# A change to a kernel

A Trainium2 kernel in raw Bass. Each change is traced through the code before it is run; then its result is given, and at the end why.

## The inputs

From the reference program:

~~~python
D_MODEL = 1024
BATCH = 1
SEQ = 4096
DEPTH = 1
DEC_BATCH = 8
DEC_SEQ = 16
PAST_LEN = 1024
CHUNK = 64
PLE_DIM = 256
H_A = 8
DK = 64
DV = 64
W_A = H_A * DV
QKV_A = 2 * H_A * DK + H_A * DV
CONV_W = 4
H_B = 8
D_B = 64
W_B = H_B * D_B
LEFT_CHUNKS = 8
BAND_PAST = LEFT_CHUNKS * CHUNK
MAX_REL = 128
N_REL = 2 * MAX_REL + 1
D_MIX = W_A + W_B
SPLIT_SIZES = (QKV_A, H_A, H_A, W_A, W_B, W_B, W_B, W_B)
D_PROJ = sum(SPLIT_SIZES)
EPS = 1e-6
kernel_name = 'hybrid_gdn_chunkband_streaming_step'
_drawn_inputs = setup_inputs
def setup_inputs(seed: int = 0) -> dict:
    key = jax.random.key(seed)
    ks = jax.random.split(key, 24)
    f32 = jnp.float32
    def nrm(k, shape, s):
        return jax.random.normal(k, shape, f32) * s
    wc = min(BAND_PAST, PAST_LEN)
    dt = jnp.exp(jax.random.uniform(ks[12], (DEPTH, H_A), f32, math.log(1e-3), math.log(1e-1)))
    return {
        'x_prompt': nrm(ks[0], (BATCH, SEQ, D_MODEL), 1.0),
        'x_sample': nrm(ks[1], (DEC_BATCH, DEC_SEQ, D_MODEL), 1.0),
        'state_conv': nrm(ks[2], (DEPTH, DEC_BATCH, CONV_W - 1, QKV_A), 1.0),
        'state_gdn': nrm(ks[3], (DEPTH, DEC_BATCH, H_A, DK, DV), 0.3),
        'cache_k': nrm(ks[4], (DEPTH, DEC_BATCH, wc, H_B, D_B), 1.0),
        'cache_v': nrm(ks[5], (DEPTH, DEC_BATCH, wc, H_B, D_B), 1.0),
        'p_prompt': nrm(ks[6], (DEPTH, BATCH, SEQ, PLE_DIM), 1.0),
        'p_sample': nrm(ks[7], (DEPTH, DEC_BATCH, DEC_SEQ, PLE_DIM), 1.0),
        'ln_g': 1.0 + nrm(ks[8], (DEPTH, D_MODEL), 0.05),
        'w_in': nrm(ks[9], (DEPTH, D_MODEL, D_PROJ), D_MODEL ** -0.5),
        'conv_w': nrm(ks[10], (DEPTH, CONV_W, QKV_A), CONV_W ** -0.5),
        'a_log': jnp.log(jax.random.uniform(ks[11], (DEPTH, H_A), f32, 1.0, 16.0)),
        'dt_bias': dt + jnp.log(-jnp.expm1(-dt)),
        'gdn_norm_g': 1.0 + nrm(ks[13], (DEPTH, DV), 0.05),
        'q_norm_g': 1.0 + nrm(ks[14], (DEPTH, D_B), 0.05),
        'k_norm_g': 1.0 + nrm(ks[15], (DEPTH, D_B), 0.05),
        'rel_bias': nrm(ks[16], (DEPTH, H_B, N_REL), 0.5),
        'w_out': nrm(ks[17], (DEPTH, D_MIX, D_MODEL), D_MIX ** -0.5),
        'w_ple_proj': nrm(ks[18], (DEPTH, PLE_DIM, D_MODEL), PLE_DIM ** -0.5),
        'ple_norm_g': 1.0 + nrm(ks[19], (DEPTH, D_MODEL), 0.05),
        'w_ple_gate': nrm(ks[20], (DEPTH, D_MODEL, D_MODEL), D_MODEL ** -0.5),
    }
def setup_inputs(seed=0):
    import zlib
    import numpy as np
    out = dict(_drawn_inputs(seed))
    spreads = {}
    factors = {'cache_k': 2.782,
     'gdn_norm_g': 3.034,
     'q_norm_g': 8.0,
     'rel_bias': 5.279,
     'ple_norm_g': 3.501}
    for name, (base, spread) in spreads.items():
        noise = np.random.default_rng([zlib.crc32(name.encode()), seed]).standard_normal(out[name].shape)
        drawn = base * np.exp(spread * noise) if base else spread * noise
        out[name] = jnp.asarray(drawn.astype(out[name].dtype))
    for name, factor in factors.items():
        out[name] = (out[name] * factor).astype(out[name].dtype)
    return out
~~~

## The kernel

This version passes the check below. Parts that the changes do not touch are left out, as marked.

~~~python
from contextlib import ExitStack
import concourse.bass as bass
import numpy as np
from concourse import mybir
F32 = mybir.dt.float32
F32R = mybir.dt.float32r
ACT = mybir.ActivationFunctionType
ALU = mybir.AluOpType
AX = mybir.AxisListType
P = 128
EPS = 1e-6
class Phase:
# ... lines 13 to 15 left out
    def sb(self, name, shape, dt=F32):
        return self.stack.enter_context(self.nc.sbuf_tensor(name, shape, dt))
    def ps(self, name, shape, dt=F32):
        return self.stack.enter_context(self.nc.psum_tensor(name, shape, dt))
    def sem(self, name):
        self.sems.append(self.nc.alloc_semaphore(name=name))
        return self.sems[-1]
    def end(self):
# ... lines 24 to 28 left out
    for sem, value in regs:
        if not isinstance(value, int) or value > 0:
            eng.wait_ge(sem, value)
def after_none(eng, sem, value):
    if not isinstance(value, int) or value > 0:
        eng.wait_ge(sem, value)
# ... lines 35 to 53 left out
def project_a(nc, d, s):
    D, KT, QKV = s.D, s.D // P, s.QKV
# ... lines 56 to 59 left out
    with ExitStack() as stack:
        ph = Phase(nc, stack)
# ... lines 62 to 72 left out
        ident = ph.sb("a_ident", [P, P])
# ... lines 74 to 183 left out
        def _(e):
# ... lines 185 to 192 left out
            def scale(t, a):
# ... lines 194 to 364 left out
def project_b(nc, d, s):
    D, KT = s.D, s.D // P
    TILES = s.SEQ // P
    W = s.HB * s.DB
    SEG = 5
    ZA, Q, K, V, ZB = range(SEG)
    FIRST = s.QKV + 2 * s.HA
    H, DB = s.HB, s.DB
    with ExitStack() as stack:
        ph = Phase(nc, stack)
# ... lines 375 to 390 left out
        ident = ph.sb("b_ident", [P, P])
# ... lines 392 to 479 left out
        def _(e):
# ... lines 481 to 485 left out
            def scale(t, a):
# ... lines 487 to 609 left out
def sample_conv(nc, d, s):
    G, TAPS, HALO = s.QKV // P, s.CONVW, s.CONVW - 1
    NS, TS = s.DECB, s.DECT
    R = NS * HALO
    BANK = 512
    with ExitStack() as stack:
        ph = Phase(nc, stack)
        xs = ph.sb("c_xs", [P, G, NS, HALO + TS])
        fresh = ph.sb("c_fresh", [P, G, P])
        last = ph.sb("c_last", [P, G, HALO])
# ... lines 620 to 625 left out
        ident = ph.sb("c_ident", [P, P])
# ... lines 627 to 703 left out
class Tile:
    def __init__(self, t, b, n, m=3):
        self.t, self.b, self.n, self.m = t, b, n, m
    def plus(self, k):
        return Tile(self.t + k, (self.b + k) % self.m, self.n + (self.b + k) // self.m, self.m)
    def next(self):
        return self.plus(1)
    def prev(self):
        return self.plus(-1)
    def first(self):
        return isinstance(self.t, int) and self.t == 0
# ... lines 715 to 723 left out
def delta(nc, d, s):
    NT = s.SEQ // P
    H, C = s.HA, s.DV
    PAIRS, GH = H // 2, H // 2
    W = H * C
# ... lines 729 to 738 left out
    with ExitStack() as stack:
        ph = Phase(nc, stack)
# ... lines 741 to 743 left out
        ident = ph.sb("d_ident", [P, P])
# ... lines 745 to 764 left out
        KT = three("KT", [P, PAIRS, P])
        QT = three("QT", [P, PAIRS, P])
# ... lines 767 to 862 left out
        def _(sp):
# ... lines 864 to 889 left out
            for e in range(2):
                half = slice(e * C, (e + 1) * C)
# ... lines 892 to 955 left out
        def _(e):
# ... lines 957 to 985 left out
            def values(a):
                for n in range(2):
                    e.wait_ge(t_v, 2 * a.t + n + 1)
                    x = ps_m[n][:, :].rearrange("p (a m) -> p a m", a=2)
                    y = vn[:, n * W // 2:(n + 1) * W // 2].rearrange("p (a e c) -> p a e c", a=2, e=2)
                    for h in range(2):
                        e.activation(y[:, :, h, :], x[:, :, h * (P + C):h * (P + C) + C], ACT.Copy).then_inc(s_vn, 1)
# ... lines 993 to 1027 left out
        def _(pe):
            pe.wait_ge(filled, 2)
            pe.wait_ge(cleared, 4)
            def rows(a, free):
# ... lines 1032 to 1039 left out
                nc.tensor.transpose(ps_m[3][:, 0:2 * H], ab[a.b][:, :], ident[0:2 * H, 0:2 * H]).then_inc(t_rows, 1)
# ... lines 1041 to 1096 left out
            def keys_state(a, pre):
                if pre:
                    pe.wait_ge(v_gb, a.t + 3)
                else:
                    pe.wait_ge(v_c, 4 * NT)
# ... lines 1102 to 1156 left out
        def _(v):
            v.memset(right[:, :, :, :], 0.0).then_inc(cleared, 1)
            for b in range(3):
                v.memset(S[b][:, :, :], 0.0).then_inc(cleared, 1)
                v.sem_inc(stored[b], 16)
            v.wait_ge(cleared, 4)
            for x, n in ((v_state, 2), (v_oq, 1), (v_o, 4), (v_out, 3)):
                v.sem_inc(x, n)
# ... lines 1165 to 1180 left out
            def beta_keys(a):
# ... lines 1182 to 1186 left out
                v.tensor_copy(right[C:, :, 3, :], QT[a.b][C:, :, :]).then_inc(v_qt, 1)
# ... lines 1188 to 1223 left out
            def state(a):
                old, new = S[(a.b + 2) % 3], S[a.b]
                v.wait_ge(v_state, 2 * a.t + 2)
                for e in range(2):
                    half = slice(e * C, (e + 1) * C)
                    v.tensor_tensor(sgt[half, :, :], old[half, :, half],
                                    gt[a.b][half, e::2].unsqueeze(2).to_broadcast([C, PAIRS, C]), ALU.mult).then_inc(v_sgt, 1)
                v.wait_ge(v_sgt, 2 * (a.t + 1))
                v.wait_ge(t_ds, a.t + 1)
                for e in range(2):
                    half = slice(e * C, (e + 1) * C)
                    x = ps_m[1][:, :].rearrange("p (a n) -> p a n", a=PAIRS)
                    v.tensor_tensor(new[half, :, half], sgt[half, :, :], x[half, :, half], ALU.add).then_inc(v_state, 1)
# ... lines 1237 to 1294 left out
def delta_sample(nc, d, s):
    H, C = s.HA, s.DV
    PAIRS, GH = H // 2, H // 2
    W = H * C
    NS, TS = s.DECB, s.DECT
# ... lines 1300 to 1315 left out
    with ExitStack() as stack:
        ph = Phase(nc, stack)
        masks = ph.sb("e_masks", [P, M_OWN + 1, P])
        ident = ph.sb("e_ident", [P, P])
# ... lines 1320 to 1332 left out
        KT, QT, KS, QS = (ph.sb(f"e_{k}", [P, PAIRS, P]) for k in ("KT", "QT", "KS", "QS"))
# ... lines 1334 to 1341 left out
        ps = [ph.ps(f"e_ps{i}", [P, 512]) for i in range(8)]
# ... lines 1343 to 1370 left out
        def _(sp):
            at = slice(s.SEQ, s.SEQ + P)
            sp.dma_start(conv_T[:, :, :], d.qkvT[:, at].rearrange("(g p) t -> p g t", p=P)).then_inc(conv_in, 16)
            with nc.allow_non_contiguous_dma(reason="a row of decays and betas per token, once"):
                sp.dma_start(gb[:, 0:H], d.gcT[:, at].rearrange("h t -> t h")).then_inc(loaded, 16)
                sp.dma_start(gb[:, H:], d.betaT[:, at].rearrange("h t -> t h")).then_inc(loaded, 16)
                for b in range(NS):
                    end = s.SEQ + (b + 1) * TS - 1
                    sp.dma_start(g_end[b * TS:(b + 1) * TS, :], d.gcT[:, end].partition_broadcast(TS)).then_inc(loaded, 16)
# ... lines 1380 to 1419 left out
        def _(pe):
# ... lines 1421 to 1438 left out
            for p, bank in enumerate((0, 1, 2, 6)):
                nc.tensor.matmul(ps[bank][:, :], KT[:, p, :], right[:, p, :, :], start=True, stop=True).then_inc(t_ok, 1)
# ... lines 1441 to 1487 left out
        def _(e):
            for n, name in enumerate("qk"):
# ... lines 1490 to 1492 left out
            e.activation(eg[:, :], gb[:, 0:H], ACT.Exp).then_inc(s_ok, 1)
            e.activation(gt[:, :, :], gcB[:, :, TS - 1::TS], ACT.Exp).then_inc(s_ok, 1)
            for_v(e, "td")
            e.activation(et[:, :], td[:, :], ACT.Exp).then_inc(s_ok, 1)
            for_g(e, "right 0")
            for_t(e, "K^T")
            e.activation(KT[:, :, :], pairs(ps[3][:, :]), ACT.Copy).then_inc(s_ok, 1)
            for_t(e, "bK^T")
            for h in range(2):
                half = slice(h * C, (h + 1) * C)
                e.activation(right[half, :, h, :], pairs(ps[4][:, :])[half], ACT.Copy).then_inc(s_ok, 1)
            for_t(e, "Q^T")
            e.activation(QT[:, :, :], pairs(ps[5][:, :]), ACT.Copy).then_inc(s_ok, 1)
            for h in range(2):
                half = slice(h * C, (h + 1) * C)
                e.activation(right[half, :, 2 + h, :], pairs(ps[5][:, :])[half], ACT.Copy).then_inc(s_ok, 1)
            for_g(e, "dd")
            e.activation(DT[:, :, :], dd[:, :, :], ACT.Exp).then_inc(s_ok, 1)
            def group(x, g):
                return x[:, g * GH:(g + 1) * GH, :]
            for g in range(2):
                for_t(e, f"T {g}")
                e.activation(group(T, g), pairs(ps[3 + g][:, :]), ACT.Copy).then_inc(s_ok, 1)
            for lv in range(NL):
                for g in range(2):
# ... lines 1518 to 1520 left out
                    e.activation(group(P1, g), pairs(ps[(5, 7)[g]][:, :]), ACT.Copy).then_inc(s_ok, 1)
            for_t(e, "KS^T")
            e.activation(KS[:, :, :], pairs(ps[3][:, :]), ACT.Copy).then_inc(s_ok, 1)
            for_t(e, "QS^T")
            e.activation(QS[:, :, :], pairs(ps[4][:, :]), ACT.Copy).then_inc(s_ok, 1)
            for n in range(2):
                for_t(e, f"V {n}")
                x = ps[n][:, :].rearrange("p (a m) -> p a m", a=2)
                y = vn[:, n * W // 2:(n + 1) * W // 2].rearrange("p (a e c) -> p a e c", a=2, e=2)
                for h in range(2):
                    e.activation(y[:, :, h, :], x[:, :, h * (P + C):h * (P + C) + C], ACT.Copy).then_inc(s_ok, 1)
# ... lines 1532 to 1534 left out
        def _(v):
            for n, name in enumerate("qk"):
# ... lines 1537 to 1546 left out
            v.tensor_tensor(dd[:, :, :], gcB[:, :, :], gb[:, 0:H].unsqueeze(2).to_broadcast([P, H, P]), ALU.subtract)\
# ... lines 1548 to 1552 left out
            for p, bank in enumerate((0, 1, 2, 6)):
                for_t(v, f"products {p}")
                v.tensor_tensor(NQ[:, p, :, :].rearrange("p (x e) n -> p x e n", x=2),
                                ps[bank][:, :].rearrange("p (x e n) -> p x e n", x=2, e=2),
                                DT[:, 2 * p:2 * p + 2, :].unsqueeze(1).to_broadcast([P, 2, 2, P]), ALU.mult).then_inc(v_ok, 1)
# ... lines 1558 to 1560 left out
            v.tensor_tensor(TT[:, :, :], base[:, :, :], masks[:, M_EYE:M_EYE + 1, :].to_broadcast([P, H, P]), ALU.add)\
# ... lines 1562 to 1576 left out
            for_s(v, "V 1 1")
# ... lines 1578 to 1582 left out
            for e in range(2):
                half = slice(e * C, (e + 1) * C)
                v.tensor_tensor(sgt[half, :, :].rearrange("k (p b) c -> k p b c", p=PAIRS), S[half, :, :, half],
                                gt[half, e::2, :].unsqueeze(3).to_broadcast([C, PAIRS, NS, C]), ALU.mult).then_inc(v_ok, 1)
# ... lines 1587 to 1598 left out
            for n in range(HALVES):
# ... lines 1600 to 1602 left out
                for e in range(2):
                    half = slice(e * C, (e + 1) * C)
                    v.tensor_tensor(S_new[half, p, b:b + HS, :], sgt[half, p * NS + b:p * NS + b + HS, :], x[half, :, half],
# ... lines 1606 to 1611 left out
def rel_table(nc, d, s):
    H, N = s.HB, s.NREL
    with ExitStack() as stack:
        ph = Phase(nc, stack)
# ... lines 1616 to 1625 left out
        def _(v):
            v.wait_ge(loaded, 16)
            v.tensor_copy(ext[:, N:], ext[:, N - 1:N].to_broadcast([H, s.EXT - N])).then_inc(filled, 1)
def reversal(eng, tile, filled):
    eng.memset(tile[:, :], 0.0).then_inc(filled, 1)
    eng.wait_ge(filled, 3)
    eng.affine_select(out=tile[:, :], in_=tile[:, :], compare_op=ALU.not_equal, fill=1.0, base=1 - P,
                      pattern=[[1, P]], channel_multiplier=1).then_inc(filled, 1)
def attend(nc, d, s):
    NT = s.SEQ // P
    H, C = s.HB, s.DB
    PAIRS, W = H // 2, H * C
    BACK = s.BAND // P
    KEYS = s.BAND + P
    NK = BACK + 1
    ROOT = float(C) ** 0.5
    Q0 = W
    CHUNK = 2 * P
    with ExitStack() as stack:
        ph = Phase(nc, stack)
        KT = ph.sb("f_KT", [P, PAIRS, s.SEQ])
        V = ph.sb("f_V", [P, NT, W])
        bias = ph.sb("f_bias", [P, H, KEYS])
        qk = [ph.sb(f"f_qk{i}", [P, 2 * W]) for i in range(2)]
# ... lines 1650 to 1657 stand in the diff
        o = ph.sb("f_o", [P, W])
        out = [ph.sb(f"f_out{i}", [P, W]) for i in range(2)]
        far = ph.sb("f_far", [P, H])
        ident = ph.sb("f_ident", [P, P])
        anti = ph.sb("f_anti", [P, P])
        near = [prob[i][:, 0:512].rearrange("p (h n) -> p h n", h=4) for i in range(2)]
# ... lines 1664 to 1684 stand in the diff
        stored = [ph.sem(f"f_stored{i}") for i in range(2)]
        kv_out = ph.sem("f_kv_out")
        def pipeline(iteration):
            for t in range(NT):
                iteration(Tile(t, t % 2, t // 2, 2))
        def within(a, ahead):
            return a.t + ahead < NT
# ... lines 1692 to 1703 stand in the diff
        @block.sync
        def _(sp):
            with nc.allow_non_contiguous_dma(reason="one bias per head, once"):
                sp.dma_start(far[:, :], d.rel[:, s.NREL - 1].partition_broadcast(P)).then_inc(consts, 16)
            for i in range(4):
                g, first = i % 2, (P + 1, 1)[i // 2]
                near_rows = bass.AP(tensor=d.rel_ext.tensor, offset=g * 4 * s.EXT + first, ap=[[1, P], [s.EXT, 4], [1, P]])
                sp.dma_start(near[i], near_rows).then_inc(consts, 16)
            def load(a):
                at = slice(a.t * P, (a.t + 1) * P)
                sp.dma_start(qk[a.b][:, :], d.rows_b[at, Q0:Q0 + 2 * W]).then_inc(qk_in[a.b], 16)
                sp.dma_start(V[:, a.t, :], d.rows_b[at, Q0 + 2 * W:Q0 + 3 * W]).then_inc(v_in[a.b], 16)
            load(Tile(0, 0, 0, 2))
            load(Tile(1, 1, 0, 2))
            keep = slice(s.SEQ - s.BAND, s.SEQ)
            sp.dma_start(d.k_p, d.rows_b[keep, Q0 + W:Q0 + 2 * W]).then_inc(kv_out, 16)
            sp.dma_start(d.v_p, d.rows_b[keep, Q0 + 2 * W:Q0 + 3 * W]).then_inc(kv_out, 16)
            def store(a):
                sp.wait_ge(out_ok, a.t + 1)
# ... lines 1723 to 1730 stand in the diff
                if not a.first():
                    store(a.prev())
            pipeline(iteration)
            store(Tile(NT - 1, 1, NT // 2 - 1, 2))
            sp.wait_ge(kv_out, 32)
            for b in range(2):
                sp.wait_ge(stored[b], 16 * (1 + NT // 2))
        @block.gpsimd
        def _(g):
            identity(g, ident, filled)
            reversal(g, anti, filled)
            g.wait_ge(bias_ok, 5)
            g.memset(bias[C:, :, 0:C], -BIG).then_inc(masked, 1)
            g.wait_ge(masked, 1)
            g.memset(bias[0:C, :, KEYS - C:], -BIG).then_inc(masked, 1)
        @block.scalar
        def _(e):
# ... lines 1748 to 1818 stand in the diff
                    pe.wait_ge(kT_ok, a.t + 1)
                after_none(pe, neg_ok, heads_before(a, 2 * pair))
                first, n = keys(a)
                for at in range(0, n * P, CHUNK):
                    end = min(at + CHUNK, n * P)
                    for e in range(2):
                        rows = slice(e * C, (e + 1) * C)
                        last = nc.tensor.matmul(score[e][:, at:end], QT[a.b][rows, pair, :],
                                                KT[rows, pair, first * P + at:first * P + end], start=True, stop=True)
                        if end == n * P:
                            last.then_inc(score_ps, 1)
# ... lines 1830 to 1949 stand in the diff
            v.wait_ge(bias_ok, 5)
            negated(first, 0)
            negated(first, 1)
            pipeline(iteration)
            finish(Tile(NT - 1, 1, NT // 2 - 1, 2))
def attend_sample(nc, d, s):
    NS, TS = s.DECB, s.DECT
    H, C = s.HB, s.DB
    PAIRS, W = H // 2, H * C
    KT, KEYS = s.BAND // P, s.BAND + TS
    MAX_REL = (s.NREL - 1) // 2
    ROOT = float(C) ** 0.5
    Q0 = W
    assert H * TS == P and NS % 2 == 0
    with ExitStack() as stack:
        ph = Phase(nc, stack)
        rows = ph.sb("g_rows", [P, 2 * W])
        QT = ph.sb("g_QT", [P, PAIRS, P])
        newT = ph.sb("g_newT", [P, PAIRS, P])
        v_new = ph.sb("g_v_new", [TS, NS, W])
# ... lines 1970 to 1975 left out
        kT = ph.sb("g_kT", [P, PAIRS, KEYS])
        bias = ph.sb("g_bias", [P, KEYS])
        nearA = ph.sb("g_nearA", [P, P])
        nearB = ph.sb("g_nearB", [TS, P])
        neg, prob = ph.sb("g_neg", [P, KEYS]), ph.sb("g_prob", [P, KEYS])
        probT = ph.sb("g_probT", [P, KT, P])
        prob_new = ph.sb("g_prob_new", [TS, P])
        low, total, inv = (ph.sb(f"g_{x}", [P, 1]) for x in ("low", "total", "inv"))
# ... lines 1984 to 1987 left out
        ident, anti = ph.sb("g_ident", [P, P]), ph.sb("g_anti", [P, P])
        ps_k = [ph.ps(f"g_ps_k{i}", [P, 512]) for i in range(2)]
        score = ph.ps("g_score", [P, 1024])
        turn = ph.ps("g_turn", [P, 1024])
        psO = ph.ps("g_psO", [P, W])
# ... lines 1993 to 2001 left out
        score_ps, neg_ok, prob_ok, turn_ps = (ph.sem(f"g_{x}") for x in ("score_ps", "neg_ok", "prob_ok", "turn_ps"))
        probT_ok, new_ok, o_ps, inv_ok = (ph.sem(f"g_{x}") for x in ("probT_ok", "new_ok", "o_ps", "inv_ok"))
        own_ok, om_ok, c_ps, out_ok = (ph.sem(f"g_{x}") for x in ("own_ok", "om_ok", "c_ps", "out_ok"))
# ... lines 2005 to 2014 left out
        def within(a, ahead):
            return not isinstance(a.t, int) or a.t + ahead < NS
        HALF = KEYS // 2
# ... lines 2018 to 2021 left out
        def _(sp):
            fresh = slice(s.SEQ, s.SEQ + P)
# ... lines 2024 to 2045 left out
            def iteration(a):
                if within(a, 2):
                    sp.wait_ge(kT_ps, PAIRS * (a.t + 1))
                    load_k(a.plus(2))
                    sp.wait_ge(o_ps, a.t + 1)
                    load_v(a.plus(2))
            pipeline(sp, iteration)
            sp.wait_ge(out_ok, NS)
# ... lines 2054 to 2056 left out
        def _(g):
            identity(g, ident, filled)
# ... lines 2059 to 2062 left out
        def _(e):
            def front(a):
                for i in range(PAIRS // 2):
                    e.wait_ge(kT_ps, PAIRS * a.t + 2 * i + 1)
                    after_none(e, score_ps, a.t)
                    e.activation(kT[:, 2 * i, 0:s.BAND], ps_k[0][:, :], ACT.Copy).then_inc(kT_even, 1)
                e.wait_ge(neg_ok, a.t + 1)
                after_none(e, turn_ps, a.t)
                after_none(e, inv_ok, a.t)
                e.activation(prob[:, :], neg[:, :], ACT.Exp, scale=-1.0, bias=low[:, :], accum_out=total[:, :])\
                    .then_inc(prob_ok, 1)
            def iteration(a):
                e.wait_ge(turn_ps, a.t + 1)
                after_none(e, o_ps, a.t)
                e.activation(probT[:, :, :], turn[:, 0:KT * P].rearrange("p (k n) -> p k n", k=KT), ACT.Copy)\
                    .then_inc(probT_ok, 1)
                if within(a, 1):
                    front(a.plus(1))
# ... lines 2081 to 2083 left out
        def _(pe):
            pe.wait_ge(filled, 4)
            pe.wait_ge(consts, CONSTS)
            for n, bank in ((0, ps_k[0]), (1, ps_k[1])):
                for p in range(PAIRS):
                    at = slice(n * W + p * P, n * W + (p + 1) * P)
                    last = nc.tensor.transpose(bank[:, p * P:(p + 1) * P], rows[:, at], ident[:, :])
                last.then_inc(start_ps, 1)
            nc.tensor.matmul(psO[:, 0:P], nearA[:, :], anti[:, :], start=True, stop=True).then_inc(start_ps, 1)
            nc.tensor.matmul(psO[:, P:P + TS], nearB[:, :], anti[0:TS, P - TS:], start=True, stop=True).then_inc(start_ps, 1)
            pe.wait_ge(start_ok, 6)
            def front(a):
                def keys(p):
                    if p >= 2 or not a.first():
                        done = (PAIRS // 2) * a.t + p // 2
                        pe.wait_ge((kT_even, kT_odd)[p % 2], done)
                    if p == 0:
                        pe.wait_ge(k_in[a.b], 16 * (a.n + 1))
                    for j in range(KT):
                        last = nc.tensor.transpose(ps_k[p % 2][:, j * P:(j + 1) * P], k[a.b][:, j, p * P:(p + 1) * P],
                                                   ident[:, :])
                    last.then_inc(kT_ps, 1)
                def scores(p):
                    pe.wait_ge((kT_even, kT_odd)[p % 2], (PAIRS // 2) * a.t + p // 2 + 1)
                    if p == 0:
                        pe.wait_ge(qb_ok, 2 * (a.t + 1))
                        pe.wait_ge(kn_ok, a.t + 1)
                        after_none(pe, neg_ok, a.t)
                    q, first, last = QB[a.b][:, p * P:(p + 1) * P], p == 0, p == PAIRS - 1
                    for n in range(2):
                        mm = nc.tensor.matmul(halves(score[:, :], 512)[:, n, 0:HALF], q, halves(kT[:, p, :], HALF)[:, n, :],
# ... lines 2115 to 2122 left out
            def turn_prob(a):
                pe.wait_ge(prob_ok, a.t + 1)
                after_none(pe, probT_ok, a.t)
                after_none(pe, new_ok, a.t)
                for j in range(KT):
                    nc.tensor.transpose(turn[:, j * P:(j + 1) * P], prob[:, j * P:(j + 1) * P], ident[:, :])
                nc.tensor.transpose(turn[0:TS, KT * P:(KT + 1) * P], prob[:, KT * P:], ident[:, :]).then_inc(turn_ps, 1)
            def values(a):
                pe.wait_ge(probT_ok, a.t + 1)
                pe.wait_ge(new_ok, a.t + 1)
                pe.wait_ge(v_in[a.b], 16 * (a.n + 1))
                after_none(pe, om_ok, a.t)
                for j in range(KT):
                    nc.tensor.matmul(psO[:, :], probT[:, j, :], v_[a.b][:, j, :], start=j == 0, stop=False)
                nc.tensor.matmul(psO[:, :], prob_new[:, :], v_new[:, a.t, :], start=False, stop=True).then_inc(o_ps, 1)
# ... lines 2138 to 2152 left out
        def _(v):
            v.wait_ge(filled, 4)
            v.tensor_reduce(fold[:, :], ident[:, :].rearrange("p (h q) -> p q h", h=H), AX.X, ALU.add).then_inc(start_ok, 1)
# ... lines 2156 to 2160 left out
            v.tensor_scalar(bias[:, KEYS - P:], psO[:, 0:P], ROOT, None, ALU.mult).then_inc(start_ok, 1)
            v.tensor_scalar(bias[:, KEYS - P - TS:KEYS - P], psO[:, P:P + TS], ROOT, None, ALU.mult).then_inc(start_ok, 1)
            v.wait_ge(start_ok, 5)
            far = KEYS - P - TS
            v.tensor_copy(bias[:, 0:far], bias[:, far:far + 1].to_broadcast([P, far])).then_inc(start_ok, 1)
            v.wait_ge(start_ok, 6)
            v.wait_ge(cleared, 2)
            def front(a):
                after_none(v, score_ps, a.t - 1)
                for e in range(2):
                    half = slice(e * C, (e + 1) * C)
                    x = QB[a.b][half, :].rearrange("p (a n) -> p a n", a=PAIRS)[:, :, e * TS:(e + 1) * TS]
                    v.tensor_copy(x, QT[half, :, bass.ds(a.t * TS, TS)]).then_inc(qb_ok, 1)
# ... lines 2174 to 2178 left out
                waits_apart(v, (start_ok, 6), [(score_ps, a.t + 1), (prob_ok, a.t)])
# ... lines 2180 to 2182 left out
            def gate(a):
                v.wait_ge(c_ps, a.t + 1)
                v.tensor_tensor(out[:, a.t, :], psC[0:TS, :], zb[:, a.t, :], ALU.mult).then_inc(out_ok, 1)
            def iteration(a):
                v.wait_ge(prob_ok, a.t + 1)
                v.reciprocal(inv[:, :], total[:, :]).then_inc(inv_ok, 1)
                v.wait_ge(inv_ok, a.t + 1)
                v.tensor_scalar(own_inv[:, :], own[:, :], inv[:, :], None, ALU.mult).then_inc(own_ok, 1)
                v.wait_ge(turn_ps, a.t + 1)
                after_none(v, o_ps, a.t)
                v.tensor_copy(prob_new[:, :], turn[0:TS, KT * P:(KT + 1) * P]).then_inc(new_ok, 1)
# ... lines 2194 to 2197 left out
                v.wait_ge(o_ps, a.t + 1)
                v.wait_ge(own_ok, a.t + 1)
                after_none(v, c_ps, a.t)
                v.tensor_tensor(om[:, :].rearrange("p (h c) -> p h c", h=H), psO[:, :].rearrange("p (h c) -> p h c", h=H),
                                own_inv[:, :].unsqueeze(2).to_broadcast([P, H, C]), ALU.mult).then_inc(om_ok, 1)
# ... lines 2203 to 2205 left out
def combine(nc, d, s):
    D, KT = s.D, s.D // P
# ... lines 2208 to 2216 left out
    with ExitStack() as stack:
        ph = Phase(nc, stack)
# ... lines 2219 to 2236 left out
        ident = ph.sb("h_ident", [P, P])
# ... lines 2238 to 2265 left out
        def half(n):
            return slice(n * BANK, (n + 1) * BANK)
# ... lines 2268 to 2274 left out
        def within(a, ahead):
            return not isinstance(a.t, int) or a.t + ahead < TILES
# ... lines 2277 to 2329 left out
        def _(sc):
            def split_weight(k):
                weight_hi(sc, k, stages, parts_hi, w_in, w_hi_ok)
            def split_m(a):
                sc.wait_ge(mT_ps, a.t + 1)
                sc.activation(mT_hi[:, :, :], psT[:, :].rearrange("p (k n) -> p k n", k=MT), ACT.Copy).then_inc(m_hi, 1)
# ... lines 2336 to 2341 left out
            def iteration(a):
                sc.wait_ge(hT_ps, a.t + 1)
                sc.activation(hT_hi[:, :, :], psT[:, :].rearrange("p (k n) -> p k n", k=KT), ACT.Copy).then_inc(h_hi, 1)
                sc.wait_ge(pT_ps, a.t + 1)
                sc.activation(pT_hi[:, :, :], psE[:, 0:s.PLE].rearrange("p (k n) -> p k n", k=PT), ACT.Copy).then_inc(p_hi, 1)
# ... lines 2347 to 2352 left out
                for n in range(HALVES):
# ... lines 2354 to 2356 left out
                    sc.activation(sig[:, half(n)], psG[:, half(n)], ACT.Sigmoid).then_inc(sig_ok, 1)
# ... lines 2358 to 2414 left out
        def _(v):
            for b in range(2):
                v.sem_inc(stored[b], 16)
            v.sem_inc(e_ok, HALVES)
# ... lines 2419 to 2421 left out
            def low(lo, hi, ps, there, done, a):
# ... lines 2423 to 2428 left out
            def residual(a):
# ... lines 2430 to 2432 left out
                for n in range(HALVES):
                    v.wait_ge(h_ps, HALVES * a.t + n + 1)
                    v.tensor_tensor(h[a.b][:, half(n)], psH[:, half(n)], x[:, half(n)], ALU.add).then_inc(h_ok, 1)
# ... lines 2436 to 2442 left out
            def iteration(a):
# ... lines 2444 to 2455 left out
                for n in range(HALVES):
                    v.wait_ge(sig_ok, HALVES * a.t + n + 1)
                    v.wait_ge(e_ok, HALVES * (a.t + 1) + n + 1)
                    v.tensor_tensor(e[:, half(n)], sig[:, half(n)], e[:, half(n)], ALU.mult).then_inc(ge_ok, 1)
                v.wait_ge(stored[a.b], 16 * (a.n + 1))
                for n in range(HALVES):
                    v.wait_ge(ge_ok, HALVES * a.t + n + 1)
                    v.tensor_tensor(y[a.b][:, half(n)], e[:, half(n)], h[a.b][:, half(n)], ALU.add).then_inc(y_ok, 1)
# ... lines 2464 to 2536 left out
~~~

## The check

Each version is built for the chip and then run in the instruction-level simulator with its race detector on. The run must end, and the outputs must be finite and agree with the reference within bounds. A version can fail by a data race, a semaphore race, a deadlock, NaN or inf, wrong values, a read of memory that it has not written, or a refusal by the build. The simulator fills memory that was never written with NaN and refuses most reads of bytes that still belong to an earlier tile.

## Change 1, to the kernel above

~~~diff
--- before.py
+++ after.py
@@ -1650,8 +1650,9 @@
         zb = [ph.sb(f"f_zb{i}", [P, W]) for i in range(2)]
         QT = [ph.sb(f"f_QT{i}", [P, PAIRS, P]) for i in range(2)]
         neg = [ph.sb(f"f_neg{i}", [P, KEYS]) for i in range(2)]
-        prob = [ph.sb(f"f_prob{i}", [P, KEYS]) for i in range(2)]
-        probT = [ph.sb(f"f_probT{i}", [P, NK, P]) for i in range(2)]
+        prob = [ph.sb(f"f_prob{i}", [P, KEYS]) for i in range(4)]
+        probT = [ph.sb(f"f_probT{i}", [P, NK, P]) for i in range(4)]
+        oT = ph.sb("f_oT", [P, PAIRS, P])
         low = [ph.sb(f"f_low{i}", [P, H]) for i in range(2)]
         total = [ph.sb(f"f_total{i}", [P, H]) for i in range(2)]
         inv = [ph.sb(f"f_inv{i}", [P, H]) for i in range(2)]
@@ -1664,21 +1665,23 @@
         near += [probT[i][:, 0:4, :] for i in range(2)]
         score = [ph.ps(f"f_score{i}", [P, 1024]) for i in range(2)]
         turn = ph.ps("f_turn", [P, 1024])
-        psO = ph.ps("f_psO", [P, 1024])
+        psO = ph.ps("f_psO", [P, PAIRS * P])
+        psR = ph.ps("f_psR", [P, W])
         consts, filled = ph.sem("f_consts"), ph.sem("f_filled")
         near_ps, bias_ok, masked = ph.sem("f_near_ps"), ph.sem("f_bias_ok"), ph.sem("f_masked")
         qk_in = [ph.sem(f"f_qk_in{i}") for i in range(2)]
         v_in = [ph.sem(f"f_v_in{i}") for i in range(2)]
         z_in = [ph.sem(f"f_z_in{i}") for i in range(2)]
-        qkT_ps = ph.sem("f_qkT_ps")
+        k_ps, q_ps = ph.sem("f_k_ps"), ph.sem("f_q_ps")
         qT_ok = ph.sem("f_qT_ok")
         kT_ok = ph.sem("f_kT_ok")
         score_ps = ph.sem("f_score_ps")
         neg_ok = ph.sem("f_neg_ok")
         prob_ok = ph.sem("f_prob_ok")
         turn_ps = ph.sem("f_turn_ps")
-        probT_ok = ph.sem("f_probT_ok")
+        even_ok, odd_ok = ph.sem("f_even_ok"), ph.sem("f_odd_ok")
         o_ps = ph.sem("f_o_ps")
+        oT_ok, back_ps = ph.sem("f_oT_ok"), ph.sem("f_back_ps")
         inv_ok = ph.sem("f_inv_ok")
         o_ok = ph.sem("f_o_ok")
         out_ok = ph.sem("f_out_ok")
@@ -1692,12 +1695,8 @@
         def keys(a):
             back = min(a.t, BACK)
             return a.t - back, back + 1
-        def slot(a, h):
-            if h < 0:
-                return None if a.first() else (a.prev(), h + H)
-            if h < H:
-                return a, h
-            return (a.plus(1), h - H) if within(a, 1) else None
+        def pairs_before(a, p):
+            return PAIRS * a.t + p
         def heads_before(a, h):
             return H * a.t + h
         block = stack.enter_context(nc.Block())
@@ -1723,8 +1722,8 @@
                 sp.dma_start(d.mixed[slice(a.t * P, (a.t + 1) * P), W:2 * W], out[a.b][:, :]).then_inc(stored[a.b], 16)
             def iteration(a):
                 if within(a, 2):
-                    sp.wait_ge(qkT_ps, a.t + 1)
-                    sp.wait_ge(o_ps, heads_before(a, 1))
+                    sp.wait_ge(q_ps, a.t + 1)
+                    sp.wait_ge(o_ps, pairs_before(a, 1))
                     load(a.plus(2))
                 after_none(sp, out_ok, a.t - 1)
                 sp.dma_start(zb[a.b][:, :], d.rows_b[slice(a.t * P, (a.t + 1) * P), Q0 + 3 * W:Q0 + 4 * W]).then_inc(z_in[a.b], 16)
@@ -1748,71 +1747,72 @@
             def probabilities(a, h):
                 g = heads_before(a, h)
                 e.wait_ge(neg_ok, g + 1)
-                after_none(e, turn_ps, g - 1)
+                after_none(e, turn_ps, g - 3)
                 if h == 0:
-                    e.wait_ge(inv_ok, 2 * a.t + 2)
+                    after_none(e, inv_ok, a.t - 1)
                 n = keys(a)[1] * P
-                e.activation(prob[h % 2][:, 0:n], neg[h % 2][:, 0:n], ACT.Exp, scale=-1.0, bias=low[a.b][:, h:h + 1],
+                e.activation(prob[h % 4][:, 0:n], neg[h % 2][:, 0:n], ACT.Exp, scale=-1.0, bias=low[a.b][:, h:h + 1],
                              accum_out=total[a.b][:, h:h + 1]).then_inc(prob_ok, 1)
             def take_k(a):
-                e.wait_ge(qkT_ps, a.t + 1)
-                e.activation(KT[:, :, slice(a.t * P, (a.t + 1) * P)], turn[:, 0:PAIRS * P].rearrange("p (a m) -> p a m", a=PAIRS),
+                e.wait_ge(k_ps, a.t + 1)
+                e.activation(KT[:, :, slice(a.t * P, (a.t + 1) * P)], psR[:, :].rearrange("p (a m) -> p a m", a=PAIRS),
                              ACT.Copy).then_inc(kT_ok, 1)
             def transposed(a, h):
                 g = heads_before(a, h)
                 e.wait_ge(turn_ps, g + 1)
-                after_none(e, o_ps, g - 1)
+                after_none(e, o_ps, g // 2 - 1)
                 n = keys(a)[1]
-                e.activation(probT[h % 2][:, 0:n, :], turn[:, 0:n * P].rearrange("p (k n) -> p k n", k=n), ACT.Copy)\
-                    .then_inc(probT_ok, 1)
+                e.activation(probT[h % 4][:, 0:n, :], turn[:, 0:n * P].rearrange("p (k n) -> p k n", k=n), ACT.Copy)\
+                    .then_inc(even_ok, 1)
+            def take_o(a):
+                e.wait_ge(o_ps, pairs_before(a, PAIRS))
+                after_none(e, back_ps, a.t)
+                e.activation(oT[:, :, :], psO[:, :].rearrange("p (a n) -> p a n", a=PAIRS), ACT.Copy).then_inc(oT_ok, 1)
             def iteration(a):
-                def exp(h):
-                    if at := slot(a, h):
-                        probabilities(*at)
-                def copy(h):
-                    if at := slot(a, h):
-                        transposed(*at)
-                exp(2)
-                copy(1)
-                exp(3)
-                copy(2)
-                exp(4)
-                copy(3)
-                exp(5)
+                transposed(a, 0)
+                probabilities(a, 2)
+                if not a.first():
+                    take_o(a.prev())
+                probabilities(a, 3)
+                transposed(a, 2)
+                probabilities(a, 4)
+                probabilities(a, 5)
                 if within(a, 1):
                     take_k(a.plus(1))
-                copy(4)
-                exp(6)
-                copy(5)
-                exp(7)
-                copy(6)
-                exp(8)
-                copy(7)
-                exp(9)
-                copy(8)
+                transposed(a, 4)
+                probabilities(a, 6)
+                probabilities(a, 7)
+                transposed(a, 6)
+                if within(a, 1):
+                    probabilities(a.plus(1), 0)
+                    probabilities(a.plus(1), 1)
             first = Tile(0, 0, 0, 2)
             take_k(first)
             e.wait_ge(bias_ok, 5)
             probabilities(first, 0)
-            transposed(first, 0)
             probabilities(first, 1)
             pipeline(iteration)
+            take_o(Tile(NT - 1, 1, NT // 2 - 1, 2))
         @block.tensor
         def _(pe):
             pe.wait_ge(filled, 4)
             pe.wait_ge(consts, 16 * 5)
-            for i, bank in enumerate((score[0][:, 0:512], score[1][:, 0:512], turn[:, 0:512], psO[:, 0:512])):
+            for i, bank in enumerate((score[0][:, 0:512], score[1][:, 0:512], turn[:, 0:512], psO[:, :])):
                 for h in range(4):
                     last = nc.tensor.matmul(bank[:, h * P:(h + 1) * P], near[i][:, h, :], anti[:, :], start=True, stop=True)
                 last.then_inc(near_ps, 1)
             pe.wait_ge(bias_ok, 5)
-            def turn_qk(a):
+            def turn_k(a):
                 pe.wait_ge(qk_in[a.b], 16 * (a.n + 1))
-                for n, first in ((0, W), (1, 0)):
-                    for p in range(PAIRS):
-                        last = nc.tensor.transpose(turn[:, (n * PAIRS + p) * P:(n * PAIRS + p + 1) * P],
-                                                   qk[a.b][:, first + p * P:first + (p + 1) * P], ident[:, :])
-                last.then_inc(qkT_ps, 1)
+                after_none(pe, o_ok, a.t - 1)
+                for p in range(PAIRS):
+                    last = nc.tensor.transpose(psR[:, p * P:(p + 1) * P], qk[a.b][:, W + p * P:W + (p + 1) * P], ident[:, :])
+                last.then_inc(k_ps, 1)
+            def turn_q(a):
+                pe.wait_ge(kT_ok, a.t + 1)
+                for p in range(PAIRS):
+                    last = nc.tensor.transpose(psR[:, p * P:(p + 1) * P], qk[a.b][:, p * P:(p + 1) * P], ident[:, :])
+                last.then_inc(q_ps, 1)
             def scores(a, pair):
                 if pair == 0:
                     pe.wait_ge(qT_ok, a.t + 1)
@@ -1830,120 +1830,120 @@
             def turn_prob(a, h):
                 g = heads_before(a, h)
                 pe.wait_ge(prob_ok, g + 1)
-                after_none(pe, probT_ok, g)
-                if h == H // 2 and within(a, 1):
-                    pe.wait_ge(qT_ok, a.t + 2)
-                    pe.wait_ge(kT_ok, a.t + 2)
+                if h % 2:
+                    pe.wait_ge(even_ok, (g + 1) // 2)
+                else:
+                    after_none(pe, odd_ok, g // 2)
                 for k in range(keys(a)[1]):
-                    last = nc.tensor.transpose(turn[:, k * P:(k + 1) * P], prob[h % 2][:, k * P:(k + 1) * P], ident[:, :])
+                    last = nc.tensor.transpose(turn[:, k * P:(k + 1) * P], prob[h % 4][:, k * P:(k + 1) * P], ident[:, :])
                 last.then_inc(turn_ps, 1)
-            def values(a, h):
-                pe.wait_ge(probT_ok, heads_before(a, h) + 1)
-                if h == 0:
+            def values(a, p):
+                pe.wait_ge(even_ok, pairs_before(a, p + 1))
+                pe.wait_ge(odd_ok, pairs_before(a, p + 1))
+                if p == 0:
                     pe.wait_ge(v_in[a.b], 16 * (a.n + 1))
-                if h in (0, H // 2):
-                    after_none(pe, o_ok, 4 * a.t - 2 + 4 * h // H)
+                    after_none(pe, oT_ok, a.t)
                 first, n = keys(a)
-                p = h // 2
                 for k in range(n):
-                    last = nc.tensor.matmul(psO[:, h * P:(h + 1) * P], probT[h % 2][:, k, :], V[:, first + k, p * P:(p + 1) * P],
-                                            start=k == 0, stop=k == n - 1)
+                    for e in range(2):
+                        h = 2 * p + e
+                        last = nc.tensor.matmul(psO[e * C:(e + 1) * C, p * P:(p + 1) * P], V[:, first + k, h * C:(h + 1) * C],
+                                                probT[h % 4][:, k, :], start=k == 0, stop=k == n - 1)
                 last.then_inc(o_ps, 1)
+            def turn_back(a):
+                pe.wait_ge(oT_ok, a.t + 1)
+                for p in range(PAIRS):
+                    last = nc.tensor.transpose(psR[:, p * P:(p + 1) * P], oT[:, p, :], ident[:, :])
+                last.then_inc(back_ps, 1)
             def iteration(a):
-                def turn_one(h):
-                    if at := slot(a, h):
-                        turn_prob(*at)
-                def value(h):
-                    if at := slot(a, h):
-                        values(*at)
                 scores(a, 1)
-                turn_one(1)
-                value(-1)
-                value(0)
-                turn_one(2)
+                turn_prob(a, 0)
+                if not a.first():
+                    values(a.prev(), 3)
+                turn_prob(a, 1)
                 scores(a, 2)
-                turn_one(3)
-                value(1)
-                value(2)
+                turn_prob(a, 2)
+                if not a.first():
+                    turn_back(a.prev())
+                values(a, 0)
+                turn_prob(a, 3)
                 if within(a, 1):
-                    pe.wait_ge(probT_ok, heads_before(a, H // 2))
-                    turn_qk(a.plus(1))
+                    turn_k(a.plus(1))
                 scores(a, 3)
-                turn_one(4)
-                value(3)
-                turn_one(5)
-                value(4)
-                turn_one(6)
+                turn_prob(a, 4)
+                if within(a, 1):
+                    turn_q(a.plus(1))
+                values(a, 1)
+                turn_prob(a, 5)
                 if within(a, 1):
                     scores(a.plus(1), 0)
-                turn_one(7)
-                value(5)
-                value(6)
-                turn_one(8)
-            first = Tile(0, 0, 0, 2)
-            turn_qk(first)
+                turn_prob(a, 6)
+                values(a, 2)
+                turn_prob(a, 7)
+            first, end = Tile(0, 0, 0, 2), Tile(NT - 1, 1, NT // 2 - 1, 2)
+            turn_k(first)
+            turn_q(first)
             scores(first, 0)
-            turn_prob(first, 0)
             pipeline(iteration)
-            values(Tile(NT - 1, 1, NT // 2 - 1, 2), H - 1)
+            values(end, 3)
+            turn_back(end)
         @block.vector
         def _(v):
-            v.sem_inc(inv_ok, 4)
             for b in range(2):
                 v.sem_inc(stored[b], 16)
             v.wait_ge(consts, 16 * 5)
             v.tensor_scalar(bias[:, :, 0:KEYS - 2 * P], far[:, :].unsqueeze(2).to_broadcast([P, H, KEYS - 2 * P]), ROOT,
                             None, ALU.mult).then_inc(bias_ok, 1)
-            for i, bank in enumerate((score[0][:, 0:512], score[1][:, 0:512], turn[:, 0:512], psO[:, 0:512])):
+            for i, bank in enumerate((score[0][:, 0:512], score[1][:, 0:512], turn[:, 0:512], psO[:, :])):
                 v.wait_ge(near_ps, i + 1)
                 g, k = i % 2, KEYS - 2 * P + i // 2 * P
                 v.tensor_scalar(bias[:, g * 4:(g + 1) * 4, k:k + P], bank.rearrange("p (h n) -> p h n", h=4), ROOT, None,
                                 ALU.mult).then_inc(bias_ok, 1)
             def take_q(a):
-                v.wait_ge(qkT_ps, a.t + 1)
-                x = turn[:, :].rearrange("p (n a m) -> p n a m", n=2, a=PAIRS)
-                v.tensor_copy(QT[a.b][:, :, :], x[:, 1]).then_inc(qT_ok, 1)
+                v.wait_ge(q_ps, a.t + 1)
+                v.tensor_copy(QT[a.b][:, :, :], psR[:, :].rearrange("p (a m) -> p a m", a=PAIRS)).then_inc(qT_ok, 1)
+            def transposed(a, h):
+                g = heads_before(a, h)
+                v.wait_ge(turn_ps, g + 1)
+                after_none(v, o_ps, g // 2 - 1)
+                n = keys(a)[1]
+                v.tensor_copy(probT[h % 4][:, 0:n, :], turn[:, 0:n * P].rearrange("p (k n) -> p k n", k=n)).then_inc(odd_ok, 1)
             def negated(a, h):
                 g = heads_before(a, h)
                 waits_apart(v, (bias_ok, 5), [(score_ps, g + 1), (prob_ok, g - 1)])
                 n = keys(a)[1] * P
                 v.tensor_tensor_reduce(neg[h % 2][:, 0:n], score[h % 2][:, 0:n], bias[:, h, KEYS - n:], -1.0 / ROOT, BIG,
                                        ALU.add, ALU.min, low[a.b][:, h:h + 1]).then_inc(neg_ok, 1)
-            def half(a, n):
-                v.wait_ge(o_ps, heads_before(a, 4 * n + 4))
-                v.reciprocal(inv[a.b][:, 4 * n:4 * n + 4], total[a.b][:, 4 * n:4 * n + 4]).then_inc(inv_ok, 1)
-                v.wait_ge(inv_ok, 2 * a.t + n + 5)
-                if n == 0:
-                    after_none(v, out_ok, a.t)
-                x = psO[:, n * 512:(n + 1) * 512].rearrange("p (a m) -> p a m", a=2)
-                y = o[:, n * W // 2:(n + 1) * W // 2].rearrange("p (a e c) -> p a e c", a=2, e=2)
-                r = inv[a.b][:, 4 * n:4 * n + 4].rearrange("p (a e) -> p a e", e=2)
-                for e in range(2):
-                    v.tensor_tensor(y[:, :, e, :], x[:, :, e * (P + C):e * (P + C) + C],
-                                    r[:, :, e].unsqueeze(2).to_broadcast([P, 2, C]), ALU.mult).then_inc(o_ok, 1)
             def finish(a):
-                half(a, 1)
-                v.wait_ge(o_ok, 4 * (a.t + 1))
+                v.wait_ge(prob_ok, heads_before(a, H))
+                v.reciprocal(inv[a.b][:, :], total[a.b][:, :]).then_inc(inv_ok, 1)
+                v.wait_ge(inv_ok, a.t + 1)
+                v.wait_ge(back_ps, a.t + 1)
+                after_none(v, out_ok, a.t)
+                v.tensor_tensor(o[:, :].rearrange("p (h c) -> p h c", h=H), psR[:, :].rearrange("p (h c) -> p h c", h=H),
+                                inv[a.b][:, :].unsqueeze(2).to_broadcast([P, H, C]), ALU.mult).then_inc(o_ok, 1)
+                v.wait_ge(o_ok, a.t + 1)
                 v.wait_ge(z_in[a.b], 16 * (a.n + 1))
                 v.wait_ge(stored[a.b], 16 * (a.n + 1))
                 v.tensor_tensor(out[a.b][:, :], o[:, :], zb[a.b][:, :], ALU.mult).then_inc(out_ok, 1)
             def iteration(a):
-                def negate(h):
-                    if at := slot(a, h):
-                        negated(*at)
-                negate(2)
-                negate(3)
+                negated(a, 2)
+                negated(a, 3)
+                transposed(a, 1)
+                negated(a, 4)
+                negated(a, 5)
                 if not a.first():
                     finish(a.prev())
-                negate(4)
-                negate(5)
+                transposed(a, 3)
+                negated(a, 6)
                 if within(a, 1):
                     take_q(a.plus(1))
-                negate(6)
-                negate(7)
-                half(a, 0)
-                negate(8)
-                negate(9)
+                negated(a, 7)
+                transposed(a, 5)
+                if within(a, 1):
+                    negated(a.plus(1), 0)
+                    negated(a.plus(1), 1)
+                transposed(a, 7)
             first = Tile(0, 0, 0, 2)
             take_q(first)
             v.wait_ge(masked, 2)
~~~

### Trace

1. The diff in order.
 - `prob` and `probT` go from two to four tiles; `oT` is new.
 - `psO` shrinks to `[P, 512]`; `psR` `[P, 512]` is new.
 - `qkT_ps` becomes `k_ps` and `q_ps`; `probT_ok` becomes `even_ok` and `odd_ok`; `oT_ok` and `back_ps` are new.
 - `slot` goes and `pairs_before` comes.
 - SP: load guards move to `q_ps` and `o_ps` in pairs.
 - ACT: new thresholds, even-head copies, `take_o`, new order.
 - PE: `turn_k`/`turn_q` into `psR`, `values` per pair with V stationary, `turn_back`, new order.
 - DVE: the `inv_ok` preload goes, odd-head copies come, `finish` reads `psR`, new order.

2. Space. With NT=32, KEYS=640, NK=5, PAIRS=4, W=512, the KiB per partition are: KT 64, V 64, bias 20, qk 8, zb 4, QT 4, neg 5, prob 10, probT 10, oT 2, o 2, out 4, ident and anti 1, small tiles about 0.2. The sum is about 198.2 against roughly 208 usable. PSUM: score 4 banks, turn 2, psO 1, psR 1, which is exactly 8. Both fit.

3. Layout of the new product. `psO[e*C:(e+1)*C, p*P:(p+1)*P]` takes lhsT V `[128 keys, 64]` and rhs probT `[128 keys, 128 queries]`, giving `[64, 128]`: row e*64+c, column p*128+query. `take_o` copies it unchanged; transposing `oT[:, p, :]` puts query on the partition and column p*128+e*64+c = h*64+c. `finish` reads `"p (h c) -> p h c"` and multiplies by `inv` per h. The indices agree. Output partitions start at 0 or 64 with M=64, legal column tiles.

4. Do the two interleaved groups, each with `start=k == 0`, clear each other? Both write one bank. The Trainium skill's PSUM page says first_mm clears the bank only on the 32-partition quadrants written, and groups in different quadrants are independent. e=0 uses quadrants 0-1, e=1 quadrants 2-3. A later pair's start clears bits of finished columns, not data. For n=1 (tile 0) start and stop coincide; for n=5, k=1..4 add to set bits. Different column tiles may share a bank. The question closes.

5. `psR` has three writers.
 - `turn_k(a+1)` in iteration a waits `o_ok` ≥ a, so `finish(a-1)` has read it; `take_q(a)` was covered by `scores(a,0)` waiting `qT_ok` ≥ a+1. For tile 1 the `o_ok` threshold is 0, and no earlier finish exists.
 - `turn_q(a+1)` waits `kT_ok` ≥ a+2, the end of the ACT read.
 - `turn_back(a-1)` overwrites Q of tile a, whose reader was already waited in `scores(a,0)`.
 All three writes are ordered, as are the ACT and DVE reads between them.

6. `turn`. For odd g, `even_ok` ≥ (g+1)//2: g=5 needs 3, heads 0, 2, 4. For even g, `odd_ok` ≥ g//2: g=8 needs 4, heads 1, 3, 5, 7. Each is exactly the previous head's reader. Columns up to 640 span two banks, but each 128-wide transpose stays inside one.

7. Rotations of four. Exp of g overwrites g-4; `turn_ps` ≥ g-3 counts heads 0..g-4. Copy of g overwrites pair g//2-2; `o_ps` ≥ g//2-1 counts it. At g=5 the demand is 1, pair 0, which held head 1. `neg` remains two deep with `prob_ok` ≥ g-1. The `near` views of prob and probT 0-1 are read before `near_ps`, hence before `bias_ok` 5, which ACT waits for. These hold.

8. `psO` and `oT`. `values(a,0)` waits `oT_ok` ≥ a, so `take_o(a-1)` has read. `take_o(a)` waits `o_ps` ≥ 4a+4 and `back_ps` ≥ a. `turn_back(a)` waits `oT_ok` ≥ a+1. The initial bias read of `psO` is covered by PE waiting `bias_ok` 5.

9. Statistics. The preload of `inv_ok` is gone; do all users count from zero? ACT waits a-1 before total of tile a, meaning reciprocals 0..a-2, exactly the same-buffer tile. DVE waits a+1 after its reciprocal. `finish` waits `prob_ok` 8a+8. `o` is rewritten after `out_ok` ≥ a, and read after `o_ok` ≥ a+1. The old count of four `o_ok` per tile is gone everywhere in this phase. `low[a.b]` two tiles later is behind `prob_ok` ≥ g-1.

10. DMA semaphores. `load(a+2)` increments `qk_in` and `v_in` of the same slot. `q_ps` ≥ a+1 implies `turn_k(a)` passed its wait and both turns read qk. `o_ps` ≥ 4a+1 implies `values(a,0)` passed its `v_in` wait. zb reload waits `out_ok` ≥ a-1, after the product of tile a-2. Increments do not overlap waits. QT of a+1 is written after `q_ps` a+2, which PE issues after `scores(a-1,3)`; the PE page states that MATMULs complete in program order.

11. Deadlock, a middle trip. PE S1 needs N0, N1; T0 needs P0 and C7(a-1), which DVE does after N1(a). V3(a-1) needs C6, C7. ACT C0 follows T0; T1; DVE N2, N3 follow S1 and P0, P1. S2; P2; DVE C1 follows T1; T2. take_o(a-1) follows P2 and V3; back; V0. P3, C2 need T7(a-1), T2 and `o_ps` 4a; T3.
 Then `turn_k(a+1)` waits finish(a-1), which sits behind N4, N5; these need S2 and P2, P3, all already issued, and `back_ps` a, issued. DVE C3 follows T3. S3 needs N4, N5. P4, P5 need T0, T1; T4 needs C3; take_k follows P5 and `k_ps`; turn_q; V1. C4 needs `o_ps` 4a+1, V0; T5. N6 then take_q, N7 lead to S0(a+1). P6, C5, T6, V2; P7, C6, T7. N0' needs S0' and P6; N1' needs P7; P0' needs `inv_ok` ≥ a. C7 follows T7. No cycle.

12. First and last trips. At a=0 the a-1 work is skipped and nonpositive thresholds vanish in `after_none`. At a=31 the a+1 work is skipped on every engine; then V3, turn_back, take_o and finish run with `Tile(31, 1, 15, 2)`. `z_in` needs 256, supplied by sixteen odd tiles. SP keeps only the `out_ok`, `kv_out` and `stored` waits. `finish(a-1)` needs zb of a-1, which SP issued one trip earlier after `o_ps` 4(a-1)+1, already met. This ends.

13. Operands. DVE `tensor_copy` and ACT copies read fp32 PSUM and write fp32 SBUF; `finish` has one PSUM input. New names are written before read: `oT` by `take_o`, `prob[2..3]` by exp, `probT[2..3]` by copies over the same n blocks that `values` reads. Nothing here fails.

14. Weighing. No fault was found. The riskiest accesses are the shared `psR` bank, closed by `after_none(pe, o_ok, a.t - 1)` with `kT_ok` and `qT_ok`, and the interleaved halves of `psO`, closed by the quadrant rule. The forecast is a pass, with residual doubt over builder handling of column tiles.

Verdict before the run: it passes the check (chance of passing: 88 in 100).

### Result

The version passed the check. It also gave the right result on a Trainium2 chip.

## Why change 1 passed

A near version failed with a semaphore race:

~~~text
SemaphoreRace: PE (I-9329) waits for semaphore $107 f_v_in0 >= 16, which can be met by SP (I-7699) (incremented it to 16) and also by SP (I-7706) (incremented it to 32): on hardware the wait may pass after either.
~~~

From that version to this one:

~~~diff
--- before.py
+++ after.py
@@ -1696,8 +1696,4 @@
             back = min(a.t, BACK)
             return a.t - back, back + 1
-        def slot(a, h):
-            if h < H:
-                return a, h
-            return (a.plus(1), h - H) if within(a, 1) else None
         def pairs_before(a, p):
             return PAIRS * a.t + p
@@ -1728,4 +1724,5 @@
                 if within(a, 2):
                     sp.wait_ge(q_ps, a.t + 1)
+                    sp.wait_ge(o_ps, pairs_before(a, 1))
                     load(a.plus(2))
                 after_none(sp, out_ok, a.t - 1)
~~~

The most exposed place is the V semaphore in SP's `iteration`. `load(a.plus(2))` increments `v_in[a.b]`, the semaphore on which PE's `values(a, 0)` waits with `pe.wait_ge(v_in[a.b], 16 * (a.n + 1))`. `q_ps`, like `qkT_ps` before it, is an early signal: `turn_q(a)` runs in the trip before `values(a, 0)`, and for tile 0 before the loop. For tile 0, `sp.wait_ge(q_ps, 1)` therefore lets SP issue tile 2's V load while PE may still be short of its wait for 16.

`sp.wait_ge(o_ps, pairs_before(a, 1))` closes this. `o_ps` reaches 4a+1 only through `values(a, 0)`, which has then passed its `v_in` wait. The rule comes from the message: a wait must not be satisfiable by a later increment that is ordered neither after the wait nor after the increments that the wait counts.

The near version lacks this line, and its run names PE's wait on `f_v_in0` >= 16, met by SP at 16 and also at 32. These are the V loads of tiles 0 and 2. The removed `slot` had no remaining callers in this phase and plays no part.

The shared `psR` is held by `kT_ok`, `qT_ok` and `o_ok`. The last `turn_back` has no `turn_k` between it and the previous `turn_back`; it is ordered through `odd_ok`, because DVE's `transposed(a, 7)` comes after `finish(a.prev())`. The halves of `psO` rest on the skill's rule that start flags clear per quadrant.

The trace in hindsight. The forecast was right. Step 10 decided it: `o_ps` ≥ 4a+1 implies that `values(a,0)` has passed its `v_in` wait, exactly the line the near version lacks. Step 5 is incomplete: it covers `turn_back(a-1)` only inside the loop, where it overwrites Q. The final `turn_back(end)` overwrites the result of `turn_back` for tile 30, which `finish` reads, and its order comes through `odd_ok`, `o_ps` and `oT_ok`, which the step does not name. Step 14's doubt about "builder handling of column tiles" is settled by the pass, and the correct chip result supports step 4's quadrant argument for the interleaved groups.

To carry over. When a DMA reload is released by the signal of an early stage, check for every semaphore the reload increments that its release also implies either that the consumer has passed the previous wait on that semaphore or that the increments which that wait counts have arrived.
